# A change to a kernel

A Trainium2 kernel in Tile. Each change is traced through the code before it is run; then its result is given, and at the end why.

## The inputs

From the reference program:

~~~python
D_MODEL = 1024
BATCH = 1
SEQ = 1024
DEPTH = 1
DEC_BATCH = 8
DEC_SEQ = 4
PAST_LEN = 8192
PAGE_SIZE = 128
A_WIDTH = D_MODEL // 2
A_HEAD_DIM = 64
A_HEADS = A_WIDTH // A_HEAD_DIM
A_DECAY_LORA = 64
A_AAA_LORA = 64
A_MV_LORA = 32
A_GATE_LORA = 128
GN_EPS_A = 64e-5
B_WIDTH = D_MODEL - A_WIDTH
B_HEADS = 4
B_DV = B_WIDTH // B_HEADS
B_DK = B_DV // 2
B_KW = B_HEADS * B_DK
B_GATE_LORA = 16
GLA_LOGIT_NORM = 16.0
GLA_CHUNK = 64
RMS_EPS = 1e-5
D_FF = 2816
CONV_W = 3
ALPHA = (2 * DEPTH) ** 0.25
BETA = (8 * DEPTH) ** -0.25
LN_EPS = 1e-5
SHIFT_W = 3 * A_WIDTH + A_DECAY_LORA + A_AAA_LORA + A_GATE_LORA
GLA_IN_W = 2 * B_KW + 2 * B_WIDTH + B_GATE_LORA
IN_W = SHIFT_W + GLA_IN_W
kernel_name = 'hybrid_rwkv7_gla_convglu_step'
_first_inputs = setup_inputs
_narrow_inputs = setup_inputs
~~~

The reference program's inputs, by name, type and shape:

~~~text
x_prompt: float32 [1, 1024, 1024]
x_sample: float32 [8, 4, 1024]
state_rwkv: float32 [1, 8, 8, 64, 64]
state_shift: float32 [1, 8, 1, 1792]
state_gla: float32 [1, 8, 4, 64, 128]
state_conv: float32 [1, 8, 2, 2816]
w_in: float32 [1, 1024, 3344]
tok_mu: float32 [1, 1792]
w0: float32 [1, 512]
w_lora_up: float32 [1, 64, 512]
a0: float32 [1, 512]
a_lora_up: float32 [1, 64, 512]
g_lora_up: float32 [1, 128, 512]
k_k: float32 [1, 512]
k_a: float32 [1, 512]
r_k: float32 [1, 8, 64]
lnx_g: float32 [1, 512]
lnx_b: float32 [1, 512]
vres_bias: float32 [0, 512]
vres_down: float32 [0, 512, 32]
vres_up: float32 [0, 32, 512]
gla_f_up: float32 [1, 16, 256]
gla_f_bias: float32 [1, 256]
gla_norm_g: float32 [1, 128]
w_out: float32 [1, 1024, 1024]
ln1_g: float32 [1, 1024]
ln1_b: float32 [1, 1024]
w_up: float32 [1, 1024, 5632]
conv_w: float32 [1, 3, 2816]
conv_b: float32 [1, 2816]
w_down: float32 [1, 2816, 1024]
ln2_g: float32 [1, 1024]
ln2_b: float32 [1, 1024]
~~~

## The kernel

This version passes the check below. Parts that the changes do not touch are left out, as marked.

~~~python
import math
from contextlib import ExitStack
import concourse.bass as bass
import concourse.tile as tile
from concourse import mybir
from concourse.masks import make_identity
from concourse._compat import with_exitstack
F32 = mybir.dt.float32
F32R = mybir.dt.float32r
AF = mybir.ActivationFunctionType
ALU = mybir.AluOpType
AX = mybir.AxisListType
PSUM = bass.MemoryType.PSUM
P = 128
D = 1024
KT = 8
NP = 1024
NB = 8
NS = 4
NSAM = NB * NS
NT = NP + NSAM
NSHIFT = 14
DFF = 2816
NF = DFF // P
CH = 64
ALPHA = 2.0 ** 0.25
LN_EPS = 1e-5
GN_EPS = 64e-5
RMS_EPS = 1e-5
DEC = math.exp(-0.5)
HALVES = ((0, 512, ((0, 512),)), (512, 544, ((0, 272), (272, 544))))
V_MU, V_W0, V_A0, V_KK, V_KA, V_RK, V_LG, V_LB, V_FB, V_NG, V_G1, V_B1 = (
    0, 14, 18, 22, 26, 30, 34, 38, 42, 44, 45, 53)
NV = 61
# ... lines 35 to 42 left out
):
    nc = tc.nc
    act, dve, pool, pe, sp = nc.scalar, nc.vector, nc.gpsimd, nc.tensor, nc.sync
    cp = ctx.enter_context(tc.tile_pool(name="cp", bufs=1))
    def rtok(t0):
        return x_prompt[0, t0:t0 + P, :] if t0 < NP else x_sample.rearrange("b t d -> (b t) d")
    def ytok(t0):
        return y_p[0, t0:t0 + P, :] if t0 < NP else y_s.rearrange("b t d -> (b t) d")
    def f(ap):
        return ap.bitcast(F32)
    ident = cp.tile([P, P], F32, name="ident")
    make_identity(nc, ident)
    mask = cp.tile([P, P], F32, name="mask")
# ... lines 56 to 62 left out
    smask = cp.tile([P, 64], F32, name="smask")
# ... lines 64 to 71 left out
    seqp = cp.tile([P, NB], F32, name="seqp")
# ... lines 73 to 79 left out
    seqf = cp.tile([P, NB, NB, NS], F32, name="seqf")
# ... lines 81 to 83 left out
    ones2 = cp.tile([P, P], F32, name="ones2")
# ... lines 85 to 87 left out
    mean2 = cp.tile([P, P], F32, name="mean2")
    pool.tensor_scalar(mean2, ones2, 1.0 / 64, 0.0, ALU.mult, ALU.add)
    cmat = cp.tile([P, P], F32, name="cmat")
    dve.tensor_tensor(cmat, ident, mean2, ALU.subtract)
    mean1 = cp.tile([P, P], F32, name="mean1")
    pool.memset(mean1, 1.0 / 128)
    mhalf = cp.tile([P, 2], F32, name="mhalf")
# ... lines 95 to 101 left out
    smk = cp.tile([P, 544], F32, name="smk")
# ... lines 103 to 105 left out
    eps = cp.tile([P, 3], F32, name="eps")
# ... lines 107 to 110 left out
    vec = cp.tile([P, NV], F32, name="vec")
    cvec = cp.tile([P, 4, NF], F32, name="cvec")
    omu = cp.tile([P, NSHIFT], F32, name="omu")
    oka = cp.tile([P, 4], F32, name="oka")
    hwa = cp.tile([P, 8], F32, name="hwa")
    hng = cp.tile([P, 1], F32, name="hng")
    sst = cp.tile([P, NSHIFT, NB], F32, name="sst")
    sct = cp.tile([P, NF, 16], F32, name="sct")
    nsh = cp.tile([P, NSHIFT, 9], F32, name="nsh")
    halo = cp.tile([P, NSHIFT], F32, name="halo")
    def col(j):
        return vec[:, j:j + 1]
    with tc.tile_pool(name="p0", bufs=1) as p0, tc.tile_pool(name="p0s", bufs=2, space=PSUM) as ps0:
        vr = p0.tile([NV, P], F32, name="vr")
# ... lines 125 to 140 left out
        cr = p0.tile([4 * NF, P], F32, name="cr")
        act.dma_start(cr[0:3 * NF, :], conv_w.rearrange("o j (n c) -> (o j n) c", c=P))
        act.dma_start(cr[3 * NF:4 * NF, :], conv_b.rearrange("o (n c) -> (o n) c", c=P))
        sr = p0.tile([NB, NSHIFT * P], F32, name="sr")
        act.dma_start(sr, state_shift.rearrange("o b z c -> (o b z) c"))
        scr = p0.tile([16, DFF], F32, name="scr")
        act.dma_start(scr, state_conv.rearrange("o b j c -> (o b j) c"))
        pv = ps0.tile([P, 512], F32, name="pv", tag="a")
# ... lines 149 to 155 left out
        pc_ = ps0.tile([P, 512], F32, name="pc_", tag="a")
# ... lines 157 to 164 left out
    drp = ctx.enter_context(tc.tile_pool(name="drp", bufs=1, space=bass.MemoryType.DRAM))
    od = [drp.tile([P, KT, 512], F32, name=f"od{i}") for i in range(2)]
    obs = cp.tile([P, KT, NSAM], F32, name="obs")
    sbon = cp.tile([P, 4, NSAM], F32, name="sbon")
    right = ExitStack()
    c1 = ExitStack()
    cx = ExitStack()
    psx = ExitStack()
    p1 = c1.enter_context(tc.tile_pool(name="p1", bufs=1))
    px = cx.enter_context(tc.tile_pool(name="px", bufs=1))
    rr_ = right.enter_context(tc.tile_pool(name="rr_", bufs=1, side="right"))
    pg = psx.enter_context(tc.tile_pool(name="pg", bufs=2, space=PSUM))
    pt = psx.enter_context(tc.tile_pool(name="pt", bufs=2, space=PSUM))
    pr = psx.enter_context(tc.tile_pool(name="pr", bufs=1, space=PSUM))
    pss = psx.enter_context(tc.tile_pool(name="pss", bufs=1, space=PSUM))
    po = psx.enter_context(tc.tile_pool(name="po", bufs=2, space=PSUM))
    lw = p1.tile([P, 512], F32, name="lw")
    act.dma_start(lw[0:64, :], w_lora_up[0])
    act.dma_start(lw[64:128, :], a_lora_up[0])
    gw = p1.tile([P, 512], F32, name="gw")
    act.dma_start(gw, g_lora_up[0])
    fw = p1.tile([16, 256], F32, name="fw")
    act.dma_start(fw, gla_f_up[0])
    srw = [rr_.tile([P, 2, 64], F32, name=f"srw{g}", tag=f"S{g}", bufs=2) for g in range(2)]
    sgl = [p1.tile([P, P], F32, name=f"sgl{p}") for p in range(2)]
    for t in srw + sgl:
        pool.memset(t, 0.0)
    sar = p1.tile([P, 4, 2, NSAM], F32, name="sar")
    sbk = p1.tile([P, 4, 2, NSAM], F32, name="sbk")
    sv = p1.tile([P, 4, NSAM], F32, name="sv")
    spc = p1.tile([P, 4, NB], F32, name="spc")
    E = rr_.tile([P, 16, 2, P], F32, name="E")
    UV = rr_.tile([P, 16, P], F32, name="UV")
    bkT = rr_.tile([P, 16, P], F32, name="bkT")
    X = rr_.tile([P, 16, CH], F32, name="X")
    ar = rr_.tile([P, 16, 2, CH], F32, name="ar")
    bon = rr_.tile([P, 2, 512], F32, name="bon")
    for h in range(2):
        pool.memset(X[64 * h + 32:64 * h + 64, :, 0:32], 0.0)
    def interleave(chain, fill, scale=1.0):
        credit = 0.0
        for need in chain:
            credit += need * scale
            while credit > 0.0:
                got = next(fill, None)
                if got is None:
                    break
                credit -= got
        for _ in fill:
            pass
    def s1(shape, name, i):
        return rr_.tile(shape, F32, name=name, tag=f"s{i}")
    def win_tile(c0, m=P):
        out = []
        for k0 in (0, 4):
            raw = px.tile([P, 4, m], F32, name="wraw", tag="wraw", bufs=3)
            sp.dma_start(raw, w_in[0, 128 * k0:128 * k0 + 512, c0:c0 + m].rearrange("(k p) c -> p k c", p=P))
            wh = px.tile([P, 4, m], F32R, name="wh", tag="wh", bufs=4)
            act.copy(wh, raw)
            wl = px.tile([P, 4, m], F32R, name="wl", tag="wl", bufs=4)
            pool.tensor_tensor(wl, raw, f(wh), ALU.subtract)
            out += [(wh[:, j, :], wl[:, j, :]) for j in range(4)]
        return out
    def gemm(ps, ws, s, e, m=P):
        for k in range(KT):
            wh, wl = ws[k]
            o = ps[:m, 0:e - s]
            pe.matmul(o, wh, xh[:, k, s:e], start=k == 0, stop=False)
            pe.matmul(o, wh, xl[:, k, s:e], start=False, stop=False)
            pe.matmul(o, wl, xh[:, k, s:e], start=False, stop=k == KT - 1)
            if k % 2 == 1:
                yield (e - s) / 400.0
    def gtile():
        return pg.tile([P, 512], F32, name="g", tag="g")
    def ttile():
        return pt.tile([P, 512], F32, name="t", tag="t")
    def s3(ap):
        return ap.rearrange("p (b t) -> p b t", t=NS)
    def c3(ap):
        return ap[:, 0:512].rearrange("p (c t) -> p c t", t=CH)
    def rsqrt_ln(out, src, bias, scale):
        act.activation(out, src, AF.Ln, bias=bias, scale=scale)
        act.activation(out, out, AF.Exp, scale=-0.5)
    def rwkv_chain(g, hf, gx, pcs):
# ... lines 249 to 258 left out
        lt = rr_.tile([P, 1024], F32, name="lt", tag="bk")
# ... lines 260 to 292 left out
        ps = ttile()
# ... lines 294 to 302 left out
        ps = ttile()
# ... lines 304 to 321 left out
        ps = ttile()
# ... lines 323 to 327 left out
        for h in range(2):
            b_ = 64 * h + 32
            (act.copy if h else dve.tensor_copy)(yb[b_:b_ + 32].rearrange("p c t -> p (c t)"), ps[b_:b_ + 32, :])
        yield 1.5
        ps = ttile()
        for c in range(16):
            for h in range(2):
# ... lines 335 to 337 left out
        for h in range(2):
            a_ = 64 * h
            (act.copy if h else dve.tensor_copy)(X[a_:a_ + 32, :, 32:64],
                                                 ps[a_:a_ + 32, :].rearrange("p (c t) -> p c t", c=16))
        yield 1.5
        S = srw[g]
        UVr = UV.rearrange("p (a c) v -> p a c v", a=2)
        ops = [po.tile([P, 512], F32, name="ops", tag="o") for _ in range(2)]
        for c in range(8):
            pS = rr_.tile([P, 2, 64], F32, name="pS", tag="pS", bufs=2)
            pool.tensor_tensor(pS, S, pcs[:, :, c:c + 1].to_broadcast([P, 2, 64]), ALU.mult)
            rp = pr.tile([P, 512], F32, name="rp", tag="r")
            for a in range(2):
                ci = 8 * a + c
                for h in range(2):
                    own = slice(64 * h, 64 * h + 64)
                    oth = slice(64 - 64 * h, 128 - 64 * h)
                    o = rp[oth, 64 * a:64 * a + 64]
                    pe.matmul(o, ar[own, ci, 0, :], S[own, a, :], start=True, stop=False,
                              tile_position=(64 * h, 64 - 64 * h))
                    pe.matmul(o, E[own, ci, h, 0:64], UV[own, ci, own], start=False, stop=True,
                              tile_position=(64 * h, 64 - 64 * h))
            Rt = rr_.tile([P, 2, 64], F32, name="Rt", tag="Rt", bufs=2)
            act.copy(Rt.rearrange("p a v -> p (a v)"), rp[:, 0:128])
            yield 1.0
            up = pr.tile([P, 512], F32, name="up", tag="r")
# ... lines 364 to 373 left out
            sps = pss.tile([P, 512], F32, name="sps", tag="s")
# ... lines 375 to 380 left out
            Sn = rr_.tile([P, 2, 64], F32, name="Sn", tag=f"S{g}", bufs=2)
# ... lines 382 to 393 left out
            S = Sn
            yield 0.7
        srw[g] = S
        osb = [p1.tile([P, 512], F32, name="osb", tag="gosb", bufs=2) for _ in range(2)]
        sqs = [p1.tile([P, 512], F32, name="sqo", tag="sqo", bufs=2) for _ in range(2)]
# ... lines 399 to 429 left out
    def rwkv_samples(g, gx):
        nat = [p1.tile([P, 4, P], F32, name=f"nat{a}", tag=f"qa{a}") for a in range(2)]
        s0t = p1.tile([P, 2, NB, 64], F32, name="s0t", tag="SV0")
        ue = p1.tile([P, 2, NB, 64], F32, name="ue", tag="SV1")
        ax = p1.tile([P, 2, NB, NSAM], F32, name="ax", tag="kt")
        small = p1.tile([P, 4, 2, 64], F32, name="small", tag="gosb", bufs=2)
        Es, suv, sbt, Rs = [small[:, i] for i in range(4)]
        us = p1.tile([P, 2, 2, 64], F32, name="us", tag="gosb", bufs=2)
# ... lines 438 to 452 left out
        ps = ttile()
# ... lines 454 to 463 left out
        ps = ttile()
# ... lines 465 to 474 left out
        rp = pr.tile([P, 512], F32, name="rp", tag="r")
# ... lines 476 to 491 left out
        for it in range(3):
            up = pr.tile([P, 512], F32, name="up", tag="r")
# ... lines 494 to 503 left out
        ops = po.tile([P, 512], F32, name="ops", tag="o")
# ... lines 505 to 516 left out
        ons = p1.tile([P, 4, NSAM * 2], F32, name="ons", tag="sqo", bufs=2)
        osb, sq, on = ons[:, 0], ons[:, 1], ons[:, 2]
# ... lines 519 to 524 left out
        for a in range(2):
            p = 2 * g + a
            sps = pss.tile([P, 512], F32, name="sps", tag="s")
# ... lines 528 to 559 left out
    def gla_chain(gp, hf, st):
        qa, ep, kT, S, sg, n, blocks = st["qa"], st["ep"], st["kT"], st["S"], st["sg"], st["n"], st["blocks"]
        ops = [po.tile([P, 512], F32, name="gops", tag="o") for h in range(2)]
        for c in range(8):
            pS = p1.tile([P, P], F32, name="gpS", tag="gpS", bufs=2)
            sps = pss.tile([P, 512], F32, name="gsps", tag="s")
            for h in range(2):
                own = slice(64 * h, 64 * h + 64)
                oth = slice(64 - 64 * h, 128 - 64 * h)
                pcv = ep[own, c * CH + CH - 1:c * CH + CH]
                dve.tensor_scalar_mul(pS[own, :], S[h][own, c, :], pcv)
                pe.matmul(sps[own, 0:P], kT[oth, c, :], S[h][oth, c, :], start=True, stop=True,
                          tile_position=(64 - 64 * h, 64 * h))
                dst = S[h][own, c + 1, :] if c < 7 else sgl[gp][own, :]
                dve.scalar_tensor_tensor(dst, sps[own, 0:P], pcv, pS[own, :], ALU.mult, ALU.add)
            for h in range(2):
                pe.matmul(ops[h][:, c * CH:(c + 1) * CH], S[h][:, c, :], qa[h][:, c * CH:(c + 1) * CH],
                          start=True, stop=True)
            yield 1.2
        osb = []
        for h in range(2):
            t = p1.tile([P, 544], F32, name="gosb", tag="gosb", bufs=2)
            act.copy(t[:, 0:512], ops[h])
            osb.append(t)
        yield 1.0
        if hf:
            yield from gla_samples(gp, st, osb)
        sqs = [p1.tile([P, 544], F32, name="gsq", tag=("e4", "e5")[h]) for h in range(2)]
        for h in range(2):
            act.activation(sqs[h][:, 0:n], osb[h][:, 0:n], AF.Square)
        yield 1.0
        vs = []
        for s, e in blocks:
            for h in range(2):
                vp = ttile()
                pe.matmul(vp[:, 0:e - s], mean1, sqs[h][:, s:e], start=True, stop=True)
                vs.append((h, s, e, vp))
            for h, s, e, vp in vs:
                act.activation(sqs[h][:, s:e], vp[:, 0:e - s], AF.Ln, bias=e_ln)
            vs = []
        for h in range(2):
            act.activation(sqs[h][:, 0:n], sqs[h][:, 0:n], AF.Exp, scale=-0.5)
        yield 1.5
        for h in range(2):
            t = osb[h]
            dve.scalar_tensor_tensor(t[:, 0:n], t[:, 0:n], hng, sqs[h][:, 0:n], ALU.mult, ALU.mult)
            pool.tensor_tensor(t[:, 0:n], t[:, 0:n], sg[h][:, 0:n], ALU.mult)
            sp.dma_start(od[hf][:, 4 + 2 * gp + h, :], t[:, 0:512])
            if hf:
                pool.tensor_copy(obs[:, 4 + 2 * gp + h, :], t[:, 512:544])
            yield 1.0
    def gla_samples(gp, st, osb):
        qa, ep, kT, S, kt_ = st["qa"], st["ep"], st["kT"], st["S"], st["kt"]
        s0 = st["s0"]
        ps = ttile()
        As = p1.tile([P, 32], F32, name="As", tag="As")
        for h in range(2):
            r = slice(64 * h, 64 * h + 64)
            o = slice(64 - 64 * h, 96 - 64 * h)
            pe.matmul(ps[o, 0:32], kt_[r, 512:544], qa[h][r, 512:544], start=True, stop=True,
                      tile_position=(64 * h, 64 - 64 * h))
            dve.tensor_tensor(As[o, :], ps[o, 0:32], smask[o, 32:64], ALU.mult)
        yield 1.0
        for h in range(2):
            r = slice(64 * h, 64 * h + 64)
            o = slice(64 - 64 * h, 96 - 64 * h)
            ops = po.tile([P, 512], F32, name="gops", tag="o")
            for b in range(NB):
                pe.matmul(ops[:, NS * b:NS * b + NS], s0[b // 4][r, b % 4, :],
                          qa[h][r, 512 + NS * b:512 + NS * b + NS], start=b == 0, stop=False,
                          tile_position=(64 * h, 0), skip_group_check=True)
            pe.matmul(ops[:, 0:32], S[h][o, 8, :], As[o, :], start=False, stop=True,
                      tile_position=(64 - 64 * h, 0), skip_group_check=True)
            act.copy(osb[h][:, 512:544], ops[:, 0:32])
        yield 1.0
        pcb = s3(ep[:, 512:544])[:, :, NS - 1]
        for j in range(2):
            ve = p1.tile([P, 4, P], F32, name="ve", tag="e3")
            sps = pss.tile([P, 512], F32, name="gsps", tag="s")
            for h in range(2):
                r = slice(64 * h, 64 * h + 64)
                o = slice(64 - 64 * h, 96 - 64 * h)
                dve.tensor_tensor(ve[o], S[h][o, 8:9, :].to_broadcast([32, 4, P]),
                                  seqp[o, 4 * j:4 * j + 4].unsqueeze(2).to_broadcast([32, 4, P]), ALU.mult)
                pe.matmul(sps[r, :], kT[o, 8, :], ve[o].rearrange("p a b -> p (a b)"),
                          start=True, stop=True, tile_position=(64 - 64 * h, 64 * h))
            sb = s0[j]
            dve.tensor_tensor(sb, sb, sps.rearrange("p (b v) -> p b v", b=4), ALU.add)
            pool.tensor_tensor(sb, sb, pcb[:, 4 * j:4 * j + 4].unsqueeze(2).to_broadcast([P, 4, P]), ALU.mult)
            for h in range(2):
                sp.dma_start(gla_s[0, 4 * j:4 * j + 4, 2 * gp + h].rearrange("b k v -> k b v"),
                             sb[64 * h:64 * h + 64])
            yield 1.0
    xh = px.tile([P, KT, 544], F32R, name="xh")
    xl = px.tile([P, KT, 544], F32R, name="xl")
    class Half:
        pass
    def shifted(H, c0, xs):
        ft = c0 // P
        ws = win_tile(c0)
        pa = p1.tile([P, 560], F32, name="pa", tag="pa")
        pas = pa[:, 513:553].rearrange("p (b t) -> p b t", t=NS + 1)
        pool.tensor_copy(pa[:, 0:1], halo[:, ft:ft + 1])
        if H.sam:
            pool.tensor_copy(pas[:, :, 0], sst[:, ft, :])
        for s, e in H.blocks:
            ps = gtile()
            yield from gemm(ps, ws, s, e)
            ep = min(e, 512)
            act.copy(pa[:, 1 + s:1 + ep], ps[:, 0:ep - s])
            if e > 512:
                act.copy(pas[:, :, 1:], s3(ps[:, 512 - s:544 - s]))
            act.activation(xs[:, s:e], ps[:, 0:e - s], AF.Identity, scale=omu[:, ft:ft + 1])
        dve.scalar_tensor_tensor(xs[:, 0:512], pa[:, 0:512], col(V_MU + ft), xs[:, 0:512],
                                 ALU.mult, ALU.add)
        if H.sam:
            dve.scalar_tensor_tensor(s3(xs[:, 512:544]), pas[:, :, 0:NS], col(V_MU + ft),
                                     s3(xs[:, 512:544]), ALU.mult, ALU.add)
            pool.tensor_copy(nsh[:, ft, 0:1], pa[:, 512:513])
            pool.tensor_copy(nsh[:, ft, 1:9], pas[:, :, NS])
        else:
            pool.tensor_copy(halo[:, ft:ft + 1], pa[:, 512:513])
    def small_mm(H, lhsT, rhs, fn):
        for s, e in H.blocks:
            ps = gtile()
            pe.matmul(ps[:, 0:e - s], lhsT, rhs[:, s:e], start=True, stop=True)
            fn(ps[:, 0:e - s], s, e)
            yield (e - s) / 600.0
    def half_start(H):
        n = H.n
        for t0 in range(0, n, P):
            w = min(P, n - t0)
            for g in range(2):
                xt = px.tile([P, 512], F32, name="xt", tag="wraw", bufs=3)
                sp.dma_start(xt[:w, :], rtok(H.base + t0)[:, 512 * g:512 * g + 512])
                ps = ttile()
                for j in range(4):
                    pe.transpose(ps[:, j * P:j * P + w], xt[:w, j * P:(j + 1) * P], ident[:w, :w])
                src = ps.rearrange("p (j t) -> p j t", j=4)[:, :, :w]
                act.copy(xh[:, 4 * g:4 * g + 4, t0:t0 + w], src)
                dve.tensor_tensor(xl[:, 4 * g:4 * g + 4, t0:t0 + w], src,
                                  f(xh[:, 4 * g:4 * g + 4, t0:t0 + w]), ALU.subtract)
                yield 0.5
        H.lx = lx = p1.tile([P, 544], F32, name="lx", tag="lx")
        yield from shifted(H, 1536, lx)
        act.activation(lx[0:64, 0:n], lx[0:64, 0:n], AF.Tanh)
        H.gx = gx = p1.tile([P, 544], F32, name="gx", tag="gx", bufs=2)
        yield from shifted(H, 1664, gx)
        act.activation(gx[:, 0:n], gx[:, 0:n], AF.Tanh, scale=0.5)
        dve.tensor_scalar(gx[:, 0:n], gx[:, 0:n], 0.5, 0.5, ALU.mult, ALU.add)
    def rwkv_prep(H, p, a, pcs):
        n, sam, lx = H.n, H.sam, H.lx
        pc0 = p * P
        sw = p1.tile([P, 544], F32, name="sw", tag="e1")
        aa = s1([P, 544], "aa", 0)
        yield from small_mm(H, lw[0:64, pc0:pc0 + P], lx[0:64, :], lambda ps, s, e: act.activation(
            sw[:, s:e], ps, AF.Tanh, bias=hwa[:, p:p + 1], scale=0.5))
        yield from small_mm(H, lw[64:128, pc0:pc0 + P], lx[64:128, :], lambda ps, s, e: act.activation(
            aa[:, s:e], ps, AF.Tanh, bias=hwa[:, 4 + p:5 + p], scale=0.5))
        dve.tensor_scalar(sw[:, 0:n], sw[:, 0:n], 0.5, 0.5, ALU.mult, ALU.add)
        dve.tensor_scalar(aa[:, 0:n], aa[:, 0:n], 0.5, 0.5, ALU.mult, ALU.add)
        cum = p1.tile([P, 544], F32, name="cum", tag="e3")
        dve.tensor_tensor_scan(cum[:, 0:n], smk[:, 0:n], sw[:, 0:n], 0.0, ALU.mult, ALU.add)
        pp = s1([P, 8, CH + 1], "pp", 1)
        pool.memset(pp[:, :, 0:1], 1.0)
        act.activation(pp[:, :, 1:], cum[:, 0:512].rearrange("p (c t) -> p c t", t=CH), AF.Exp, scale=-DEC)
        pool.tensor_copy(pcs[:, a, :], pp[:, :, CH])
        if sam:
            pps = rr_.tile([P, NB, NS + 1], F32, name="pps", tag="pps")
            pool.memset(pps[:, :, 0:1], 1.0)
            act.activation(pps[:, :, 1:], s3(cum[:, 512:544]), AF.Exp, scale=-DEC)
            pool.tensor_copy(spc[:, p, :], pps[:, :, NS])
        pin = cum
        act.activation(pin[:, 0:n], cum[:, 0:n], AF.Exp, scale=DEC)
        k = s1([P, 544], "k", 2)
        yield from shifted(H, 512 + pc0, k)
        sq = p1.tile([P, 544], F32, name="sq", tag="e1")
        act.activation(sq[:, 0:n], k[:, 0:n], AF.Square, scale=col(V_KK + p))
        rr = s1([P, 544], "r", 3)
        yield from shifted(H, pc0, rr)
        rn = p1.tile([P, 544], F32, name="rn", tag="e4")
        yield from small_mm(H, ones2, sq, lambda ps, s, e: dve.tensor_scalar_max(rn[:, s:e], ps, 1e-24))
        rsqrt_ln(rn[:, 0:n], rn[:, 0:n], 0.0, 1.0)
        kk = rn
        dve.scalar_tensor_tensor(kk[:, 0:n], k[:, 0:n], col(V_KK + p), rn[:, 0:n], ALU.mult, ALU.mult)
        arp = ar[:, 8 * a:8 * a + 8]
        bk = rr_.tile([P, 8, 2, CH], F32, name="bk", tag="bk")
        dve.scalar_tensor_tensor(arp[:, :, 0, :], c3(kk), -1.0, pp[:, :, 0:CH], ALU.mult, ALU.mult)
        if sam:
            dve.scalar_tensor_tensor(s3(sar[:, p, 0, :]), s3(kk[:, 512:544]), -1.0, pps[:, :, 0:NS],
                                     ALU.mult, ALU.mult)
        ba = kk
        pool.tensor_tensor(ba[:, 0:n], kk[:, 0:n], aa[:, 0:n], ALU.mult)
        k2 = aa
        act.activation(k2[:, 0:n], aa[:, 0:n], AF.Identity, scale=col(V_KA + p), bias=oka[:, p:p + 1])
        pool.tensor_tensor(k2[:, 0:n], k2[:, 0:n], k[:, 0:n], ALU.mult)
        for h in range(2):
            r = slice(64 * h, 64 * h + 64)
            dve.tensor_tensor(bk[r, :, 1 - h, :], c3(ba)[r], c3(pin)[r], ALU.mult)
            dve.tensor_tensor(bk[r, :, h, :], c3(k2)[r], c3(pin)[r], ALU.mult)
        if sam:
            dve.tensor_tensor(sbk[:, p, 0, :], ba[:, 512:544], pin[:, 512:544], ALU.mult)
            dve.tensor_tensor(sbk[:, p, 1, :], k2[:, 512:544], pin[:, 512:544], ALU.mult)
        dve.tensor_tensor(arp[:, :, 1, :], c3(rr), pp[:, :, 1:], ALU.mult)
        if sam:
            dve.tensor_tensor(s3(sar[:, p, 1, :]), s3(rr[:, 512:544]), pps[:, :, 1:], ALU.mult)
        rk2 = rr
        dve.scalar_tensor_tensor(rk2[:, 0:n], rr[:, 0:n], col(V_RK + p), k2[:, 0:n], ALU.mult, ALU.mult)
        v = s1([P, 544], "v", 4)
        yield from shifted(H, 1024 + pc0, v)
        if sam:
            pool.tensor_copy(sv[:, p, :], v[:, 512:544])
        for i in range(2):
            for h in range(2):
                r = slice(64 * h, 64 * h + 64)
                ps = ttile()
                for c in range(4):
                    pe.matmul(ps[:, c * P:(c + 1) * P], bk[r, 4 * i + c, :, :], arp[r, 4 * i + c, :, :],
                              start=True, stop=True)
                dve.tensor_tensor(E[:, 8 * a + 4 * i:8 * a + 4 * i + 4, h, :],
# ... lines 780 to 782 left out
        for i in range(2):
            ps = ttile()
            for c in range(4):
                pe.transpose(ps[:, c * P:(c + 1) * P], bk[:, 4 * i + c].rearrange("p a b -> p (a b)"), ident)
            act.copy(bkT[:, 8 * a + 4 * i:8 * a + 4 * i + 4].rearrange("p a b -> p (a b)"), ps)
            yield 0.5
        def bonus(ps, s, e):
            m = min(e, 512)
            dve.tensor_tensor(bon[:, a, s:m], ps[:, 0:m - s], v[:, s:m], ALU.mult)
            if e > 512:
                dve.tensor_tensor(sbon[:, p, :], ps[:, 512 - s:544 - s], v[:, 512:544], ALU.mult)
        yield from small_mm(H, ones2, rk2, bonus)
        ps = ttile()
# ... lines 796 to 804 left out
    def gla_f(H):
        ws = win_tile(3328, 16)
        H.fl = fl = p1.tile([16, 544], F32, name="fl", tag="fl")
        for s, e in H.blocks:
            ps = gtile()
            yield from gemm(ps, ws, s, e, 16)
            act.copy(fl[:, s:e], ps[0:16, 0:e - s])
    def gla_prep(H, gp, st):
        n, sam, blocks = H.n, H.sam, H.blocks
        gc0 = gp * P
        e1 = p1.tile([P, 544], F32, name="ge1", tag="e1")
        e2 = p1.tile([P, 544], F32, name="ge2", tag="e2")
        def dec(ps, s, e):
            dve.tensor_scalar(e1[:, s:e], ps, col(V_FB + gp), 0.0, ALU.add, ALU.min)
            act.activation(e2[:, s:e], ps, AF.Abs, bias=col(V_FB + gp))
# ... lines 820 to 823 left out
        cum = p1.tile([P, 544], F32, name="gcum", tag="e3")
        dve.tensor_tensor_scan(cum[:, 0:n], smk[:, 0:n], e1[:, 0:n], 0.0, ALU.mult, ALU.add)
        ep = p1.tile([P, 544], F32, name="gep", tag="gep")
# ... lines 827 to 829 left out
        qa = [p1.tile([P, 544], F32, name=f"qa{h}", tag=f"qa{h}") for h in range(2)]
        kt_ = p1.tile([P, 544], F32, name="kt_", tag="kt")
# ... lines 832 to 844 left out
        kT = p1.tile([P, 9, CH], F32, name="kT", tag="kT")
        S = [p1.tile([P, 9, P], F32, name=f"SV{h}", tag=f"SV{h}") for h in range(2)]
        for h in range(2):
# ... lines 848 to 851 left out
            vb = p1.tile([P, 544], F32, name="vb", tag="vb")
# ... lines 853 to 891 left out
        for h in range(2):
            t = p1.tile([P, 544], F32, name="sg", tag="sg", bufs=2)
            ws = win_tile(2816 + 2 * gc0 + h * P)
            for s, e in blocks:
                ps = gtile()
                yield from gemm(ps, ws, s, e)
                act.activation(t[:, s:e], ps[:, 0:e - s], AF.Tanh, scale=0.5)
                dve.scalar_tensor_tensor(t[:, s:e], t[:, s:e], 1.0, ps[:, 0:e - s], ALU.add, ALU.mult)
            sg.append(t)
        st.update(qa=qa, ep=ep, kT=kT, S=S, sg=sg, n=n, blocks=blocks, kt=kt_)
        if sam:
            s0 = [p1.tile([P, 4, P], F32, name=f"gs0{j}", tag=("e2", "e5")[j]) for j in range(2)]
            for j in range(2):
                for h in range(2):
                    sp.dma_start(s0[j][64 * h:64 * h + 64],
                                 state_gla[0, 4 * j:4 * j + 4, 2 * gp + h].rearrange("b k v -> k b v"))
            st["s0"] = s0
    def both(H, g, pcs):
        yield from rwkv_prep(H, 2 * g, 0, pcs)
        yield from rwkv_prep(H, 2 * g + 1, 1, pcs)
    def seq(*gens):
        for it in gens:
            yield from it
    def pc_tile():
        return rr_.tile([P, 2, 8], F32, name="pcs", tag="pcs", bufs=2)
    Hs = []
    for hf, (base, n, blocks) in enumerate(HALVES):
        H = Half()
        H.base, H.n, H.blocks, H.sam = base, n, blocks, hf == 1
        Hs.append(H)
    H0, H1 = Hs
    gst = [{} for _ in range(4)]
    pcs = pc_tile()
    interleave(iter(()), seq(half_start(H0), both(H0, 0, pcs)))
    interleave(rwkv_chain(0, 0, H0.gx, pcs), seq(gla_f(H0), gla_prep(H0, 0, gst[0])))
    pcs = pc_tile()
    interleave(gla_chain(0, 0, gst[0]), both(H0, 1, pcs))
    interleave(rwkv_chain(1, 0, H0.gx, pcs), gla_prep(H0, 1, gst[1]))
    pcs = pc_tile()
    interleave(gla_chain(1, 0, gst[1]), seq(half_start(H1), both(H1, 0, pcs)))
    interleave(rwkv_chain(0, 1, H1.gx, pcs), seq(gla_f(H1), gla_prep(H1, 0, gst[2])))
    pcs = pc_tile()
    interleave(seq(gla_chain(0, 1, gst[2]), rwkv_samples(0, H1.gx)), both(H1, 1, pcs))
    interleave(rwkv_chain(1, 1, H1.gx, pcs), gla_prep(H1, 1, gst[3]))
    for g in range(2):
        ps = ttile()
        for a in range(2):
            pe.transpose(ps[0:64, a * P:(a + 1) * P], srw[g][:, a, :], ident)
        so = s1([64, 256], "so", 2)
        act.copy(so, ps[0:64, 0:256])
        for a in range(2):
            p = 2 * g + a
            sp.dma_start(rwkv_p[0, 0, 2 * p:2 * p + 2].rearrange("h v k -> v h k"),
                         so[:, a * P:(a + 1) * P].rearrange("v (h k) -> v h k", h=2))
    cx.close()
    right.close()
    x1r = ctx.enter_context(tc.tile_pool(name="x1r", bufs=1, side="right"))
    xa = [x1r.tile([P, KT, 512], F32R, name=f"xa{i}") for i in range(2)]
    wop = ExitStack()
    q1 = wop.enter_context(tc.tile_pool(name="q1", bufs=1, side="right"))
    wos = []
    for k in range(KT):
        raw = q1.tile([P, D], F32, name="woraw", tag="xz", bufs=2)
        sp.dma_start(raw, w_out[0, k * P:(k + 1) * P, :])
        wh = q1.tile([P, D], F32R, name=f"woh{k}")
        act.copy(wh, raw)
        wl = q1.tile([P, D], F32R, name=f"wol{k}")
        dve.tensor_tensor(wl, raw, f(wh), ALU.subtract)
        wos.append((wh, wl))
    def stats(q, halves, w):
        st = q.tile([P, 2, 6], F32, name="st", tag="st", bufs=2)
        mv = q.tile([P, 2], F32, name="mv", tag="mv", bufs=2)
        for j in range(2):
            dve.bn_stats(st[:w, j, :], halves[j])
        dve.bn_aggr(mv[:w, :], st[:w].rearrange("p a b -> p (a b)"))
        act.activation(mv[:w, 1:2], mv[:w, 1:2], AF.Sqrt, bias=e_ln[:w])
        dve.reciprocal(mv[:w, 1:2], mv[:w, 1:2])
        return mv
    def wout(t0, x1):
        w = min(P, NT - t0)
        xo = t0 % 512 if t0 < 512 else t0 - 512
        oh = q1.tile([P, KT, P], F32R, name="oh", tag="oh", bufs=2)
        ob = q1.tile([P, KT, P], F32, name="ob", tag="ob")
        src = ob
        if t0 < NP:
            sp.dma_start(ob, od[t0 // 512][:, :, t0 % 512:t0 % 512 + P])
        else:
            src = obs
        act.copy(oh[:, :, :w], src[:, :, :w])
        ol = q1.tile([P, KT, P], F32R, name="ol", tag="ol", bufs=2)
        dve.tensor_tensor(ol[:, :, :w], src[:, :, :w], f(oh[:, :, :w]), ALU.subtract)
        xz = q1.tile([P, D], F32, name="xz", tag="xz", bufs=2)
        sp.dma_start(xz[:w, :], rtok(t0))
        for hn in range(2):
            ps = gtile()
            cs = slice(512 * hn, 512 * hn + 512)
            for k in range(KT):
                wh, wl = wos[k]
                pe.matmul(ps[:w, :], oh[:, k, :w], wh[:, cs], start=k == 0, stop=False)
                pe.matmul(ps[:w, :], ol[:, k, :w], wh[:, cs], start=False, stop=False)
                pe.matmul(ps[:w, :], oh[:, k, :w], wl[:, cs], start=False, stop=k == KT - 1)
                if k % 2 == 1:
                    yield 1.28
            dve.scalar_tensor_tensor(xz[:w, cs], xz[:w, cs], ALPHA, ps[:w, :], ALU.mult, ALU.add)
        mv = stats(q1, [xz[:w, 0:512], xz[:w, 512:1024]], w)
        dve.tensor_scalar(xz[:w, :], xz[:w, :], mv[:w, 0:1], mv[:w, 1:2], ALU.subtract, ALU.mult)
        yield 0.1
        for g in range(2):
            ps = ttile()
            for j in range(4):
                k = 4 * g + j
                pe.transpose(ps[:, j * P:j * P + w], xz[:w, k * P:(k + 1) * P], ident[:w, :w])
            u = q1.tile([P, 4, P], F32, name="u", tag="u")
            for j in range(4):
                k = 4 * g + j
                dve.tensor_scalar(u[:, j, :w], ps[:, j * P:j * P + w], col(V_G1 + k), col(V_B1 + k),
                                  ALU.mult, ALU.add)
            hd = x1[0][:, 4 * g:4 * g + 4, xo:xo + w]
            act.copy(hd, u[:, :, :w])
            pool.tensor_tensor(x1[1][:, 4 * g:4 * g + 4, xo:xo + w], u[:, :, :w], f(hd), ALU.subtract)
            yield 0.5
    interleave(seq(gla_chain(1, 1, gst[3]), rwkv_samples(1, H1.gx)), seq(*[wout(t0, xa) for t0 in range(0, 512, P)]))
    for g in range(2):
        sp.dma_start(gla_p[0, 0, 2 * g:2 * g + 2].rearrange("h k v -> (h k) v"), sgl[g])
    for g in range(4):
        m = min(4, NSHIFT - 4 * g)
        ps = ttile()
        for j in range(m):
            pe.transpose(ps[0:9, j * P:(j + 1) * P], nsh[:, 4 * g + j, :], ident)
        so = p1.tile([9, 512], F32, name="sho", tag="gosb", bufs=2)
        act.copy(so[:, 0:m * P], ps[0:9, 0:m * P])
        sp.dma_start(shift_p[0, 0, :, 512 * g:512 * g + m * P], so[0:1, 0:m * P])
        sp.dma_start(shift_s[0, :, 0, 512 * g:512 * g + m * P], so[1:9, 0:m * P])
    c1.close()
    x1l = ctx.enter_context(tc.tile_pool(name="x1l", bufs=1))
    xb = [x1l.tile([P, KT, 544], F32R, name=f"xb{i}") for i in range(2)]
    fu = ctx.enter_context(tc.tile_pool(name="fu", bufs=1))
    for t0 in range(512, NT, P):
        for _ in wout(t0, xb):
# ... lines 1031 to 1034 left out
    with ExitStack() as c3_:
        q1 = c3_.enter_context(tc.tile_pool(name="f1", bufs=1))
        q2 = c3_.enter_context(tc.tile_pool(name="f2", bufs=2))
        pup = c3_.enter_context(tc.tile_pool(name="pup", bufs=5, space=PSUM))
        pdn = c3_.enter_context(tc.tile_pool(name="pdn", bufs=3, space=PSUM))
        ncv = q1.tile([P, NF, 18], F32, name="ncv")
        ya = q1.tile([P, KT, NT], F32, name="ya")
# ... lines 1042 to 1046 left out
        def wsplit(src, tag):
            n = 2 if tag == "u" else 3
            fp = fu if tag == "u" else q2
            raw = fu.tile([P, D], F32, name="wraw", tag="wraw", bufs=2)
            sp.dma_start(raw if tag == "d" else raw.rearrange("p (k c) -> p k c", k=KT), src)
            wh = fp.tile([P, D], F32R, name="wh" + tag, tag="wh" + tag, bufs=n)
            wl = fp.tile([P, D], F32R, name="wl" + tag, tag="wl" + tag, bufs=n)
            act.copy(wh, raw)
            dve.tensor_tensor(wl, raw, f(wh), ALU.subtract)
            if tag == "u":
                return wh.rearrange("p (k c) -> p k c", k=KT), wl.rearrange("p (k c) -> p k c", k=KT)
            return wh, wl
        def up_gemm(ps, wh, wl, s, e):
            x1, o = (xa, 0) if s < 512 else (xb, 512)
            for k in range(KT):
                h_, l_ = x1[0][:, k, s - o:e - o], x1[1][:, k, s - o:e - o]
                pe.matmul(ps[:, 0:e - s], wh[:, k, :], h_, start=k == 0, stop=False)
                pe.matmul(ps[:, 0:e - s], wh[:, k, :], l_, start=False, stop=False)
                pe.matmul(ps[:, 0:e - s], wl[:, k, :], h_, start=False, stop=k == KT - 1)
        def ustile():
            return pup.tile([P, 512], F32, name="up", tag="up")
        def upproj(i):
            gwh, gwl = wsplit(w_up[0, :, i * P:(i + 1) * P].rearrange("(k p) c -> p k c", p=P), "u")
            gp = q1.tile([P, 1080], F32, name="gp", tag="gp")
# ... lines 1071 to 1081 left out
            ac = q1.tile([P, 1072], F32, name="ac", tag="ac")
# ... lines 1083 to 1088 left out
            hh = q2.tile([P, NT], F32R, name="hh", tag="hh", bufs=4)
            hl = q2.tile([P, NT], F32R, name="hl", tag="hl", bufs=4)
            for s, e in fb:
# ... lines 1092 to 1097 left out
                if e > NP:
                    sv_ = q2.tile([P, NB, NS], F32, name="svv", tag="svv")
# ... lines 1100 to 1104 left out
        def down_block(ws, hs, m, s, e):
            ms = slice(m * P, (m + 1) * P)
            ps = pdn.tile([P, 512], F32, name="dn", tag="dn")
            for j in range(len(ws)):
                wh, wl = ws[j]
                hh, hl = hs[j]
                last = j == len(ws) - 1
                pe.matmul(ps[:, 0:e - s], wh[:, ms], hh[:, s:e], start=j == 0, stop=False)
                pe.matmul(ps[:, 0:e - s], wh[:, ms], hl[:, s:e], start=False, stop=False)
                pe.matmul(ps[:, 0:e - s], wl[:, ms], hh[:, s:e], start=False, stop=last)
            dve.tensor_tensor(ya[:, m, s:e], ya[:, m, s:e], ps[:, 0:e - s], ALU.add)
        g2b = []
        def finish(t0):
# ... lines 1118 to 1125 left out
            nb = q2.tile([P, 1], F32, name="nb", tag="nb")
            dve.scalar_tensor_tensor(nb[:w], mv[:w, 0:1], -1.0, mv[:w, 1:2], ALU.mult, ALU.mult)
            yt = q2.tile([P, D], F32, name="yt", tag="hh", bufs=4)
# ... lines 1129 to 1142 left out
        for nm, src in (("g2", ln2_g), ("b2", ln2_b)):
            t = q2.tile([P, D], F32, name=nm, tag="hl", bufs=4)
            sp.dma_start(t, src[0].partition_broadcast(P))
            g2b.append(t)
        for g in range(6):
            m = min(4, NF - 4 * g)
            ps = pdn.tile([P, 512], F32, name="dn", tag="dn")
            for j in range(m):
                pe.transpose(ps[0:18, j * P:(j + 1) * P], ncv[:, 4 * g + j, :], ident)
            so = q1.tile([18, 512], F32, name="cvo", tag="gp")
# ... lines 1153 to 1155 left out
        done = 0
# ... lines 1157 to 1162 left out
_INS = ['x_prompt', 'x_sample', 'state_rwkv', 'state_shift', 'state_gla', 'state_conv',
# ... lines 1164 to 1166 left out
_OUTS = [(1, 1024, 1024), (8, 4, 1024), (1, 1, 8, 64, 64), (1, 8, 8, 64, 64), (1, 1, 1, 1792),
         (1, 8, 1, 1792), (1, 1, 4, 64, 128), (1, 8, 4, 64, 128), (1, 1, 2, 2816), (1, 8, 2, 2816)]
def kernel(**inputs):
# ... lines 1170 to 1175 left out
    for name in _INS:
        a = _np.ascontiguousarray(inputs[name])
        arrays[f"in_{name}_dram"] = a
        args.append(nc.dram_tensor(f"in_{name}_dram", a.shape, mybir.dt.from_np(a.dtype), kind="ExternalInput").ap())
    for i, shape in enumerate(_OUTS):
        args.append(nc.dram_tensor(f"out_{i}_dram", shape, F32, kind="ExternalOutput").ap())
# ... lines 1182 to 1186 left out
~~~

## The check

Each version is built for the chip and then run in the instruction-level simulator with its race detector on. The run must end, and the outputs must be finite and agree with the reference within bounds. A version can fail by a data race, a semaphore race, a deadlock, NaN or inf, wrong values, a read of memory that it has not written, or a refusal by the build. The simulator fills memory that was never written with NaN and refuses most reads of bytes that still belong to an earlier tile. Tile gives a tile its slot at its first write; tiles of one tag take their slots in the order in which the code first writes them, while other ready work may be reordered; a deadlock over slots is found when the kernel is built.

## Change 1, to the kernel above

~~~diff
--- before.py
+++ after.py
@@ -201,17 +201,41 @@
     bon = rr_.tile([P, 2, 512], F32, name="bon")
     for h in range(2):
         pool.memset(X[64 * h + 32:64 * h + 64, :, 0:32], 0.0)
-    def interleave(chain, fill, scale=1.0):
-        credit = 0.0
-        for need in chain:
-            credit += need * scale
-            while credit > 0.0:
-                got = next(fill, None)
-                if got is None:
-                    break
-                credit -= got
-        for _ in fill:
+    def weave(chain, fill):
+        done, credit, blocked, more = set(), 0.0, None, True
+        def step():
+            nonlocal credit, blocked, more
+            if blocked is not None:
+                if blocked not in done:
+                    return False
+                blocked = None
+            item = next(fill, None)
+            if item is None:
+                more = False
+                return False
+            if isinstance(item, tuple):
+                if item[0] == "done":
+                    done.add(item[1])
+                elif item[1] not in done:
+                    blocked = item[1]
+            else:
+                credit -= item
+            return True
+        for item in chain:
+            if isinstance(item, tuple):
+                if item[0] == "done":
+                    done.add(item[1])
+                else:
+                    while item[1] not in done:
+                        assert step(), item
+                    credit = 0.0
+            else:
+                credit += item
+                while credit > 0.0 and step():
+                    pass
+        while step():
             pass
+        assert not more
     def s1(shape, name, i):
         return rr_.tile(shape, F32, name=name, tag=f"s{i}")
     def win_tile(c0, m=P):
@@ -707,7 +731,7 @@
         yield from shifted(H, 1664, gx)
         act.activation(gx[:, 0:n], gx[:, 0:n], AF.Tanh, scale=0.5)
         dve.tensor_scalar(gx[:, 0:n], gx[:, 0:n], 0.5, 0.5, ALU.mult, ALU.add)
-    def rwkv_prep(H, p, a, pcs):
+    def rwkv_prep(H, p, a, pcs, free=None):
         n, sam, lx = H.n, H.sam, H.lx
         pc0 = p * P
         sw = p1.tile([P, 544], F32, name="sw", tag="e1")
@@ -740,35 +764,38 @@
         rn = p1.tile([P, 544], F32, name="rn", tag="e4")
         yield from small_mm(H, ones2, sq, lambda ps, s, e: dve.tensor_scalar_max(rn[:, s:e], ps, 1e-24))
         rsqrt_ln(rn[:, 0:n], rn[:, 0:n], 0.0, 1.0)
+        v = s1([P, 544], "v", 4)
+        yield from shifted(H, 1024 + pc0, v)
+        if sam:
+            pool.tensor_copy(sv[:, p, :], v[:, 512:544])
+        if free is not None:
+            yield ("wait", free)
         kk = rn
         dve.scalar_tensor_tensor(kk[:, 0:n], k[:, 0:n], col(V_KK + p), rn[:, 0:n], ALU.mult, ALU.mult)
         arp = ar[:, 8 * a:8 * a + 8]
         bk = rr_.tile([P, 8, 2, CH], F32, name="bk", tag="bk")
+        ba = p1.tile([P, 544], F32, name="ba", tag="e1")
+        pool.tensor_tensor(ba[:, 0:n], kk[:, 0:n], aa[:, 0:n], ALU.mult)
+        k2 = aa
+        act.activation(k2[:, 0:n], aa[:, 0:n], AF.Identity, scale=col(V_KA + p), bias=oka[:, p:p + 1])
         dve.scalar_tensor_tensor(arp[:, :, 0, :], c3(kk), -1.0, pp[:, :, 0:CH], ALU.mult, ALU.mult)
         if sam:
             dve.scalar_tensor_tensor(s3(sar[:, p, 0, :]), s3(kk[:, 512:544]), -1.0, pps[:, :, 0:NS],
                                      ALU.mult, ALU.mult)
-        ba = kk
-        pool.tensor_tensor(ba[:, 0:n], kk[:, 0:n], aa[:, 0:n], ALU.mult)
-        k2 = aa
-        act.activation(k2[:, 0:n], aa[:, 0:n], AF.Identity, scale=col(V_KA + p), bias=oka[:, p:p + 1])
+        dve.tensor_tensor(arp[:, :, 1, :], c3(rr), pp[:, :, 1:], ALU.mult)
         pool.tensor_tensor(k2[:, 0:n], k2[:, 0:n], k[:, 0:n], ALU.mult)
         for h in range(2):
             r = slice(64 * h, 64 * h + 64)
             dve.tensor_tensor(bk[r, :, 1 - h, :], c3(ba)[r], c3(pin)[r], ALU.mult)
+        for h in range(2):
+            r = slice(64 * h, 64 * h + 64)
             dve.tensor_tensor(bk[r, :, h, :], c3(k2)[r], c3(pin)[r], ALU.mult)
         if sam:
+            dve.tensor_tensor(s3(sar[:, p, 1, :]), s3(rr[:, 512:544]), pps[:, :, 1:], ALU.mult)
             dve.tensor_tensor(sbk[:, p, 0, :], ba[:, 512:544], pin[:, 512:544], ALU.mult)
             dve.tensor_tensor(sbk[:, p, 1, :], k2[:, 512:544], pin[:, 512:544], ALU.mult)
-        dve.tensor_tensor(arp[:, :, 1, :], c3(rr), pp[:, :, 1:], ALU.mult)
-        if sam:
-            dve.tensor_tensor(s3(sar[:, p, 1, :]), s3(rr[:, 512:544]), pps[:, :, 1:], ALU.mult)
         rk2 = rr
         dve.scalar_tensor_tensor(rk2[:, 0:n], rr[:, 0:n], col(V_RK + p), k2[:, 0:n], ALU.mult, ALU.mult)
-        v = s1([P, 544], "v", 4)
-        yield from shifted(H, 1024 + pc0, v)
-        if sam:
-            pool.tensor_copy(sv[:, p, :], v[:, 512:544])
         for i in range(2):
             for h in range(2):
                 r = slice(64 * h, 64 * h + 64)
@@ -906,58 +933,82 @@
                     sp.dma_start(s0[j][64 * h:64 * h + 64],
                                  state_gla[0, 4 * j:4 * j + 4, 2 * gp + h].rearrange("b k v -> k b v"))
             st["s0"] = s0
-    def both(H, g, pcs):
-        yield from rwkv_prep(H, 2 * g, 0, pcs)
-        yield from rwkv_prep(H, 2 * g + 1, 1, pcs)
     def seq(*gens):
         for it in gens:
             yield from it
-    def pc_tile():
-        return rr_.tile([P, 2, 8], F32, name="pcs", tag="pcs", bufs=2)
     Hs = []
     for hf, (base, n, blocks) in enumerate(HALVES):
         H = Half()
         H.base, H.n, H.blocks, H.sam = base, n, blocks, hf == 1
+        H.pcs = [rr_.tile([P, 2, 8], F32, name=f"pcs{g}", tag="pcs", bufs=4) for g in range(2)]
+        H.st = [{}, {}]
         Hs.append(H)
     H0, H1 = Hs
-    gst = [{} for _ in range(4)]
-    pcs = pc_tile()
-    interleave(iter(()), seq(half_start(H0), both(H0, 0, pcs)))
-    interleave(rwkv_chain(0, 0, H0.gx, pcs), seq(gla_f(H0), gla_prep(H0, 0, gst[0])))
-    pcs = pc_tile()
-    interleave(gla_chain(0, 0, gst[0]), both(H0, 1, pcs))
-    interleave(rwkv_chain(1, 0, H0.gx, pcs), gla_prep(H0, 1, gst[1]))
-    pcs = pc_tile()
-    interleave(gla_chain(1, 0, gst[1]), seq(half_start(H1), both(H1, 0, pcs)))
-    interleave(rwkv_chain(0, 1, H1.gx, pcs), seq(gla_f(H1), gla_prep(H1, 0, gst[2])))
-    pcs = pc_tile()
-    interleave(seq(gla_chain(0, 1, gst[2]), rwkv_samples(0, H1.gx)), both(H1, 1, pcs))
-    interleave(rwkv_chain(1, 1, H1.gx, pcs), gla_prep(H1, 1, gst[3]))
-    for g in range(2):
-        ps = ttile()
-        for a in range(2):
-            pe.transpose(ps[0:64, a * P:(a + 1) * P], srw[g][:, a, :], ident)
-        so = s1([64, 256], "so", 2)
-        act.copy(so, ps[0:64, 0:256])
-        for a in range(2):
-            p = 2 * g + a
-            sp.dma_start(rwkv_p[0, 0, 2 * p:2 * p + 2].rearrange("h v k -> v h k"),
-                         so[:, a * P:(a + 1) * P].rearrange("v (h k) -> v h k", h=2))
-    cx.close()
-    right.close()
-    x1r = ctx.enter_context(tc.tile_pool(name="x1r", bufs=1, side="right"))
-    xa = [x1r.tile([P, KT, 512], F32R, name=f"xa{i}") for i in range(2)]
+    def call(fn):
+        fn()
+        return
+        yield
+    def chains():
+        for hf, H in enumerate(Hs):
+            for g in range(2):
+                yield ("wait", f"P{hf}{g}")
+                yield 6.0
+                yield from rwkv_chain(g, hf, H.gx, H.pcs[g])
+                yield ("done", f"C{hf}{g}")
+                yield ("wait", f"Q{hf}{g}")
+                yield from gla_chain(g, hf, H.st[g])
+                if hf:
+                    yield from rwkv_samples(g, H.gx)
+                yield ("done", f"D{hf}{g}")
+    def fills():
+        last = None
+        for hf, H in enumerate(Hs):
+            yield from half_start(H)
+            for g in range(2):
+                for a in range(2):
+                    yield from rwkv_prep(H, 2 * g + a, a, H.pcs[g], last if a == 0 else None)
+                yield ("done", f"P{hf}{g}")
+                if last is not None:
+                    yield ("wait", "D" + last[1:])
+                last = f"C{hf}{g}"
+                if g == 0:
+                    yield from gla_f(H)
+                yield from gla_prep(H, g, H.st[g])
+                yield ("done", f"Q{hf}{g}")
+        yield ("wait", last)
+        rwkv_state_out()
+        cx.close()
+        right.close()
+        open_wout()
+        for t0 in range(0, 512, P):
+            yield from wout(t0, W.xa)
+    def rwkv_state_out():
+        for g in range(2):
+            ps = ttile()
+            for a in range(2):
+                pe.transpose(ps[0:64, a * P:(a + 1) * P], srw[g][:, a, :], ident)
+            so = s1([64, 256], "so", 2)
+            act.copy(so, ps[0:64, 0:256])
+            for a in range(2):
+                p = 2 * g + a
+                sp.dma_start(rwkv_p[0, 0, 2 * p:2 * p + 2].rearrange("h v k -> v h k"),
+                             so[:, a * P:(a + 1) * P].rearrange("v (h k) -> v h k", h=2))
+    class W:
+        pass
     wop = ExitStack()
-    q1 = wop.enter_context(tc.tile_pool(name="q1", bufs=1, side="right"))
-    wos = []
-    for k in range(KT):
-        raw = q1.tile([P, D], F32, name="woraw", tag="xz", bufs=2)
-        sp.dma_start(raw, w_out[0, k * P:(k + 1) * P, :])
-        wh = q1.tile([P, D], F32R, name=f"woh{k}")
-        act.copy(wh, raw)
-        wl = q1.tile([P, D], F32R, name=f"wol{k}")
-        dve.tensor_tensor(wl, raw, f(wh), ALU.subtract)
-        wos.append((wh, wl))
+    def open_wout():
+        x1r = ctx.enter_context(tc.tile_pool(name="x1r", bufs=1, side="right"))
+        W.xa = [x1r.tile([P, KT, 512], F32R, name=f"xa{i}") for i in range(2)]
+        W.q1 = q1 = wop.enter_context(tc.tile_pool(name="q1", bufs=1, side="right"))
+        W.wos = wos = []
+        for k in range(KT):
+            raw = q1.tile([P, D], F32, name="woraw", tag="xz", bufs=2)
+            sp.dma_start(raw, w_out[0, k * P:(k + 1) * P, :])
+            wh = q1.tile([P, D], F32R, name=f"woh{k}")
+            act.copy(wh, raw)
+            wl = q1.tile([P, D], F32R, name=f"wol{k}")
+            dve.tensor_tensor(wl, raw, f(wh), ALU.subtract)
+            wos.append((wh, wl))
     def stats(q, halves, w):
         st = q.tile([P, 2, 6], F32, name="st", tag="st", bufs=2)
         mv = q.tile([P, 2], F32, name="mv", tag="mv", bufs=2)
@@ -969,6 +1020,7 @@
         return mv
     def wout(t0, x1):
         w = min(P, NT - t0)
+        q1 = W.q1
         xo = t0 % 512 if t0 < 512 else t0 - 512
         oh = q1.tile([P, KT, P], F32R, name="oh", tag="oh", bufs=2)
         ob = q1.tile([P, KT, P], F32, name="ob", tag="ob")
@@ -986,7 +1038,7 @@
             ps = gtile()
             cs = slice(512 * hn, 512 * hn + 512)
             for k in range(KT):
-                wh, wl = wos[k]
+                wh, wl = W.wos[k]
                 pe.matmul(ps[:w, :], oh[:, k, :w], wh[:, cs], start=k == 0, stop=False)
                 pe.matmul(ps[:w, :], ol[:, k, :w], wh[:, cs], start=False, stop=False)
                 pe.matmul(ps[:w, :], oh[:, k, :w], wl[:, cs], start=False, stop=k == KT - 1)
@@ -1010,7 +1062,8 @@
             act.copy(hd, u[:, :, :w])
             pool.tensor_tensor(x1[1][:, 4 * g:4 * g + 4, xo:xo + w], u[:, :, :w], f(hd), ALU.subtract)
             yield 0.5
-    interleave(seq(gla_chain(1, 1, gst[3]), rwkv_samples(1, H1.gx)), seq(*[wout(t0, xa) for t0 in range(0, 512, P)]))
+    weave(chains(), fills())
+    xa = W.xa
     for g in range(2):
         sp.dma_start(gla_p[0, 0, 2 * g:2 * g + 2].rearrange("h k v -> (h k) v"), sgl[g])
     for g in range(4):
~~~

### Trace

1. The diff, hunk by hunk.
- `interleave` becomes `weave`: a trace-time scheduler with ("wait", x) and ("done", x) tokens. No buffer is touched.
- `rwkv_prep` gains `free`.
- In `rwkv_prep`: `v` (rr_, tag s4) and `shifted(H, 1024 + pc0, v)` move ahead of `kk`; a wait on `free` follows; `ba` becomes its own tile (p1, tag e1); writes of `arp`, `bk`, `sar`, `sbk` are reordered.
- `both` and `pc_tile` go; `pcs` tiles are made up front (tag pcs, bufs=4); `chains`, `fills`, `rwkv_state_out`, `open_wout` replace the fixed phases.
- `wout` takes `q1` and `wos` from `W`.
- `weave(chains(), fills())` runs everything; `xa = W.xa`.

2. Token order in `weave`. The chain waits P00, so fills run `half_start(H0)` and both preps (`free` is None). Chain C00 then interleaves with `gla_f` and `gla_prep(H0,0)`. After Q00 the fill enters `rwkv_prep(H0,2,0)` and blocks on C00 before `kk`. After P01 it waits D00, which the chain has yielded before its wait on P01. Last trip: wait C11, `rwkv_state_out`, `open_wout`, `wout`. Can `assert step()` fire? The chain waits P01 only after C00 and D00, and Q01 only after both as well, so the blocked token is always done. At the end `next(fill, None)` gives None, `more` is False, and `assert not more` holds. `H.gx` is read at `rwkv_chain(g, hf, H.gx, ...)` after the wait on P, when `half_start` has set it.

3. `ba` on tag e1 (bufs=1). The previous e1 tile is `sq`. Its last reader is `small_mm(H, ones2, sq, ...)`, traced before `rsqrt_ln`, and `ba` reads `kk`, which depends on that result. `ba` is read by `bk[r, :, 1 - h, :]` and `sbk[:, p, 0, :]` with no yield in between. The next e1 tile, `sw` or `ge1`, is written later in the same fill stream. `pool.tensor_tensor` has SBUF operands only, legal on GpSimd.

4. Reordered reads. `arp[:, :, 1, :]` and `s3(sar[:, p, 1, :])` read `rr` before `rk2 = rr` overwrites it; the diff keeps both above that line. `ba` reads `aa` one line before `k2 = aa` overwrites it. `kk` is now never overwritten, so `arp[:, :, 0, :]` sees the right value. Values agree with the old order.

5. `ar`, `bk`, `E`, `bon` are written only after the wait on C, so the previous `rwkv_chain` has traced all its reads. `pcs` has four tiles in four slots, each written by `pool.tensor_copy(pcs[:, a, :], pp[:, :, CH])` before P. The s0 to s4 tiles are now written during the tail of `rwkv_chain`; the lines of `rwkv_chain` that might use `s1` tags are left out.

6. Tag e4 (p1, one slot). Users printed: `rn` in `rwkv_prep`, and `sqs = [p1.tile(..., tag=("e4", "e5")[h]) ...]` in `gla_chain`. `rn` is first written by `dve.tensor_scalar_max(rn[:, s:e], ps, 1e-24)`. It is released after its last reads as `kk`: the `kk` line, `ba`, `arp[:, :, 0, :]` and, with samples, `sar[:, p, 0, :]`. In the old order no yield lay between the last `small_mm` yield and those reads. Now `shifted(H, 1024 + pc0, v)` and the wait on `free` lie there. Can the chain write `gsq` into e4 while `rn` still has reads to trace?

7. Credit for trip hf=0, g=0. Printed fill costs for H0: a 512-wide `gemm` yields 4 × 1.28 = 5.12; `small_mm` yields 0.853. Up to the `rn` yield of `rwkv_prep(H0,2,0)`: 0.853×2 + 5.12×2 + 0.853 = 12.8. Up to the `free` wait: 17.92. Two cases follow, and the chain's total in C00 rests on yields partly left out.
- Case A: the C00 credit (6.0 plus chain yields) outruns `gla_f` + `gla_prep` + 17.92. The fill blocks at C00 with `rn` written; the wait on Q00 is already met and sets credit to 0. The first `yield 1.2` of `gla_chain` unblocks the fill, which traces every `kk` read up to the next yield. e4 is then free of a=0 until `rn` of a=1.
- Case B: the credit ends inside `gla_prep`; the wait on Q00 runs it out, credit 0, and `gla_chain` starts with the fill at the top of `rwkv_prep`.

8. Case B by hand. `gla_chain` yields 8 × 1.2 + 1.0 = 10.6 before `act.activation(sqs[h]...Square)`. Fill cumulative: 0.853, 1.707, 2.99, 4.27, 5.55, 6.83, 8.11, 9.39, 10.67. The fill stops at 10.67, before `rn`. `gsq` takes e4 first. The chain yields 1.0 (total 11.6): fill reaches 11.95. The chain traces Ln and Exp, then `yield 1.5` (13.1): the fill traces `small_mm` with the first write of `rn` (12.8), `rsqrt_ln`, `win_tile`, and one gemm step (14.08). `gsq[0]` still has one read to trace, `dve.scalar_tensor_tensor(t, t, hng, sqs[h], ...)`. That read depends on nothing from `rn`. The old version had identical costs up to this point and passed, and the reason is visible: `rn` waits for the slot, the read is other ready work, and it can go first. No cycle here.

9. Case A by hand. The fill restarts at the `kk` line of a=0 with 10.6 credit. Remaining a=0 cost: E-loop yields left out, `bkT` 1.0, bonus 0.853, tail left out. Then a=1 needs 12.8 to reach `rn`. The sum exceeds 14.6, so `gsq` is written first again; the chain total of 15.1 may place `rn` near the final reads, the same acyclic pattern as step 8.

10. Trips with hf=1. `gla_samples` adds 4.0 before `gsq`: 14.6. H1 costs: `gemm` 2 × 4 × 0.68 = 5.44, `small_mm` 0.907. For C10 in case B: `rn` is first written after 0.907×2 + 10.88 = 12.69 and finishes at 13.6; `shifted` for `v` runs to 19.04. At 14.6 `rn` holds e4 with its `kk` reads untraced, and `gsq[0]` is then written. `gsq` waits for the release of `rn`, which needs `shifted(v)` only by trace position, not by data: `kk` reads `k` and `rn`, `arp` needs C10 finished. These can be scheduled first. The old order had `rn` fully traced by 14.6; this is the new exposure. Does a cycle close? `ba` needs e1, free after `sq`. `arp` waits on chain reads of `ar`, already traced. No dependence on `gsq` appears.

11. Tag e3 in that trip: `ve` in `gla_samples` is written at 12.6 while `cum`/`pin` holds e3 until the `bk` and `sbk` lines. `bk` needs `ba` and `k2`, neither needing `ve`. `sqs[1]` on e5 follows `s0[1]`, which needs `ve`; acyclic, and present before. The `pss` slot `sps` is first written after `ve`, and no fill line uses `pss`. `ttile` for `vp` comes after `gsq`; E tiles traced later wait for `vp`, while `bk` precedes them and needs no `ttile`.

12. Entry into C10's predecessor: `half_start(H1)` now follows Q01, as before it followed `gla_prep(H0,1)`. `gx` has bufs=2; `lx` was last read in `rwkv_prep(H0,3)`. `sar`, `sbk`, `sv`, `spc` are indexed by p, so `rwkv_samples(0)` reads p=0,1 while p=2,3 are written. Its tags qa, SV, kt are reused by `gla_prep(H1,1)` only after the wait on D10.

13. Pool closing. `right.close()` runs after C11, inside the chain's `gla_chain(1,1)`; in SBUF `rwkv_samples` prints only p1 tiles and ran after that close before. `od[0]` is complete at D01, before `wout` reads it.

14. Weighing. No printed line gives a certain fault. The riskiest new access is the write of s0 to s4 and e4 tiles ahead of the wait on `free`; `yield ("wait", free)` before `kk`, `arp` and `bk` closes the overwrite of `ar`, and the e4 and e3 orders have no cycle. A slot deadlock through left-out `s1` uses in `rwkv_chain` remains possible. The forecast is a pass.

Verdict before the run: it passes the check (chance of passing: 57 in 100).

### Result

The version deadlocked.

~~~text
DeadlockException: Deadlock detected!
Tile ve_6115 (needed by I-6117, InstTensorTensor from kernel.py::666) is waiting for a slot of tag 'e3' of pool 'p1' (bufs=1); all of that tag's slots are held by cum_6047.
Tile gsq_6157 (needed by I-6159, InstActivation from kernel.py::613) is waiting for a slot of tag 'e5' of pool 'p1' (bufs=1); all of that tag's slots are held by gs01_5434.
Tile rn_6330 (needed by I-6333, InstTensorScalarPtr from kernel.py::765) is waiting for a slot of tag 'e4' of pool 'p1' (bufs=1); all of that tag's slots are held by gsq_6156.
Tile wh_6744 (needed by I-6745, InstTensorCopy from kernel.py::247) is waiting for a slot of tag 'wh' (without tag= or offset=, a tile's tag is its name) of pool 'px' (bufs=4); all of that tag's slots are held by wh_6381, wh_6387, wh_6662, wh_6668.
Tile g_6394 (needed by I-6395, InstMatmult from kernel.py::256) is waiting for a slot of tag 'g' (without tag= or offset=, a tile's tag is its name) of pool 'pg' (bufs=2); all of that tag's slots are held by g_6331, g_6334.
Tile wraw_6820 (needed by I-6821, InstDMACopy from kernel.py::245) is waiting for a slot of tag 'wraw' (without tag= or offset=, a tile's tag is its name) of pool 'px' (bufs=3); all of that tag's slots are held by wraw_6742, wraw_6748, wraw_6814.
If the tiles on a line above must be live at the same time, raise bufs= for their tag or give some of them another tag.
  line 1235, in kernel: with _tile.TileContext(nc) as tc:
~~~

## Trying a fix

The message closes a ring in gla_samples and gla_chain of hf=1, g=0. ve_6115 wants e3, held by cum_6047; cum (pin) is last read with bk and sbk, which need kk, hence rn_6330. rn wants e4, held by gsq_6156. Its Exp and last read need both blocks; the second block's vp, in tag t, queues behind the first block's vp of gsq_6157. That tile wants e5, held by gs01_5434, whose update needs ve. `weave` likely let the fill run into the a=0 prep during C10, so cum is a=1's: traced before ve, its rn after gsq. Step 11 stopped at ba and k2. A repair can free ve from fill reads still untraced. Tag sqo has two slots of 512 columns and printed users only in the chain stream; moving rn there would cost space.

~~~diff
--- before.py
+++ after.py
@@ -659,5 +659,5 @@
         pcb = s3(ep[:, 512:544])[:, :, NS - 1]
         for j in range(2):
-            ve = p1.tile([P, 4, P], F32, name="ve", tag="e3")
+            ve = p1.tile([P, 4, P], F32, name="ve", tag="sqo", bufs=2)
             sps = pss.tile([P, 512], F32, name="gsps", tag="s")
             for h in range(2):
~~~

ve now waits only for sqo tiles whose reads the chain has already traced, so gs01 can drain, gsq[1] gets e5, gsq[0] finishes and rn gets e4. The tile fills 512 columns, as the sqo tiles do, so no space is added. Risks are a left-out fill use of sqo, and a later deadlock or early pool closing that this one hid. The printed orders of e4 against gsq show no further ring, so a pass is likely. Chance of passing: 80 in 100.

The patched version passed the check.

The run confirms that moving `ve` to `sqo` opens the ring, and that no later deadlock, race or early pool closing was hidden behind it; the patched version was not run on a chip. The patch cures the fault and gives up no part of the change. It adds a small wait: `ons` in `rwkv_samples`, also on `sqo`, now follows the reads of `ve`. That the ring closed in the `a=1` prep, and that no left-out fill line uses `sqo`, stayed guesses at left-out lines. `gsq` still shares e4 and e5 with the fill. The try says that the `sqo` tiles fill 512 columns; of the printed ones only those of `rwkv_chain` do, while `ons` has 256, and the slot keeps its size either way.

## Why change 1 failed

The check's text gives the rule: tiles of one tag are first written in code order, and a wait over slots that closes on itself is found at the build. The passing kernel had the same tags. There the fill started at the top of `rwkv_prep`, so `rn` was first written between credit 12.69 and 13.6, ahead of `gsq` at 14.6. `weave` lets the fill run ahead and shifts that phase.

On a chip. The build stops while the instructions are being ordered, so no program exists and nothing reaches a chip.

The trace in hindsight. Step 10 ran `hf=1` only "in case B", with `rn` ahead of `gsq`. Case A, the fill resuming at `kk`, was run only for `hf=0` in step 9. Step 7's two cases also leave out a start between them, with the fill part-way through the `a=0` prep. For `hf=1` the printed costs before the `a=1` `rn` are 1.0 + 0.907 + 1.813 + 10.88 = 14.6, plus any further yields. That equals or exceeds the chain's 14.6, so `gsq` takes e4 first.

Step 11 listed several of the edges and closed wrongly. "`bk` needs `ba` and `k2`, neither needing `ve`" stopped short: `ba` needs `rn`, and where `gsq` is written first `rn` waits for e4, from which the ring runs on to `ve`. "acyclic, and present before" assumed that the old order of `rn` and `gsq` survived. Step 11 noted `vp` on `ttile` but did not see that, with two blocks, releasing `sqs[0]` needs `sqs[1]`.

Step 14, "the e4 and e3 orders have no cycle", is therefore false. The deadlock it allowed for, through `s1` tags, is not the one reported.

To carry over. When a change shifts how two generators interleave and both use the same tags, work out the first-write order per tag for every phase the fill can be in, including the trips with extra work. Then follow each slot's release through all shared tags, PSUM tags included, until the chain ends or loops.
